# A change to a kernel

A Trainium2 kernel in Tile for eight cores. Each change is traced through the code before it is run; then its result is given, and at the end why.

## The inputs

From the reference program:

~~~python
D_MODEL = 1024
BATCH = 1
SEQ = 1024
DEPTH = 2
GRID_W = 64
CTX_LEN = 256
N_MIXERS = 2
HEAD_DIM = 64
N_HEADS = D_MODEL // HEAD_DIM
A_KV_HEADS = 4
A_GROUPS = N_HEADS // A_KV_HEADS
A_WINDOW = 128
A_BLOCK = 128
A_INNER = N_HEADS * HEAD_DIM
A_KV_DIM = A_KV_HEADS * HEAD_DIM
A_IN_DIM = 2 * A_INNER + 2 * A_KV_DIM
B_KH_MAX = 8
B_KW = 16
B_QW = 16
B_REG_W = 2 * B_KW
B_INNER = N_HEADS * HEAD_DIM
B_IN_DIM = 4 * B_INNER
ROPE_BASE = 10000.0
LN_EPS = 1e-5
NEG_INF = -1e30
DEEPNORM_ALPHA = (2.0 * DEPTH) ** 0.25
DEEPNORM_BETA = (8.0 * DEPTH) ** -0.25
N_LAYERS_A = (DEPTH + 1) // 2
N_LAYERS_B = DEPTH // 2
kernel_name = "hybrid_window_gqa_neighbourhood_diffusion_trunk"
_drawn_inputs = setup_float32
def setup_float32(seed: int = 0) -> dict:
    key = jax.random.key(0)
    ks = jax.random.split(key, 14)
    f32 = jnp.float32
    d = D_MODEL
    return {
        "x": jax.random.normal(ks[0], (BATCH, SEQ, d), f32),
        "c": jax.random.normal(ks[1], (BATCH, d), f32),
        "ctx": jax.random.normal(ks[2], (BATCH, CTX_LEN, d), f32),
        "c_ctx": jax.random.normal(ks[3], (d,), f32),
        "w_ada": jax.random.normal(ks[4], (DEPTH, d, 3 * d), f32) * d ** -0.5,
        "b_ada": 0.01 * jax.random.normal(ks[5], (DEPTH, 3 * d), f32),
        "ln_g": 1.0 + 0.05 * jax.random.normal(ks[6], (DEPTH, d), f32),
        "ln_b": 0.02 * jax.random.normal(ks[7], (DEPTH, d), f32),
        "a_w_in": jax.random.normal(ks[8], (N_LAYERS_A, d, A_IN_DIM), f32) * d ** -0.5,
        "a_w_out": jax.random.normal(ks[9], (N_LAYERS_A, A_INNER, d), f32) * (A_INNER ** -0.5 * DEEPNORM_BETA),
        "a_sink": 0.5 * jax.random.normal(ks[10], (N_LAYERS_A, N_HEADS), f32),
        "b_w_in": jax.random.normal(ks[11], (N_LAYERS_B, d, B_IN_DIM), f32) * d ** -0.5,
        "b_w_out": jax.random.normal(ks[12], (N_LAYERS_B, B_INNER, d), f32) * (B_INNER ** -0.5 * DEEPNORM_BETA),
        "b_rel_bias": 0.5 * jax.random.normal(ks[13], (N_LAYERS_B, N_HEADS, 2 * B_KH_MAX - 1, 2 * B_KW - 1), f32),
    }
def setup_float32(seed=0):
    import zlib
    import numpy as np
    out = dict(_drawn_inputs(seed))
    spreads = {}
    factors = {'b_ada': 8.0, 'a_sink': 34.269, 'b_rel_bias': 4.999, 'ctx': 2.826}
    for name, (base, spread) in spreads.items():
        noise = np.random.default_rng([zlib.crc32(name.encode()), seed]).standard_normal(out[name].shape)
        drawn = base * np.exp(spread * noise) if base else spread * noise
        out[name] = __import__('jax').numpy.asarray(drawn.astype(out[name].dtype))
    for name, factor in factors.items():
        out[name] = (out[name] * factor).astype(out[name].dtype)
    return out
def setup_inputs():
    return {k: jnp.asarray(v).astype(jnp.bfloat16) for k, v in setup_float32(0).items()}
~~~

## The kernel

This version passes the check below. Parts that the changes do not touch are left out, as marked.

~~~python
import math
import ml_dtypes
import numpy as np
import concourse.bass as bass
from concourse.libnrt import get_dma_mask_from_physical, logical_to_physical_core_id
from concourse.replica_groups import CoreAddress
from concourse import mybir
BF = mybir.dt.bfloat16
F32 = mybir.dt.float32
ACT = mybir.ActivationFunctionType
ALU = mybir.AluOpType
NPBF = ml_dtypes.bfloat16
GROUPS = [list(range(8))]
ALPHA = (2.0 * 2) ** 0.25
EPS = 1e-5
CORES = ("core_a", "core_b", "hbm")
CS = (0, 8, 24, 32)
TYPE = (0, 1, 1, 2)
OFF = (0, -8, -16)
NEG = -1e30
def input_shard_spec():
    return {
        "w_ada": (None, None, CORES),
        "b_ada": (None, CORES),
        "b_rel_bias": (None, CORES, None, None),
    }
def rope_tables():
    t = np.arange(1024)
    inv = 10000.0 ** (-np.arange(16) / 16.0)
    ang = np.zeros((64, 1024))
    for d in range(64):
        pos = (t // 64) if d < 32 else (t % 64)
        ang[d] = pos * inv[d % 16]
    ang = np.concatenate([ang, ang], 0)
    return np.cos(ang).astype(NPBF), np.sin(ang).astype(NPBF)
def rope_perm():
    m = np.zeros((128, 128), np.float32)
    for base in range(0, 128, 32):
        for i in range(16):
            m[base + 16 + i, base + i] = -1.0
            m[base + i, base + 16 + i] = 1.0
    return m.astype(NPBF)
def halo_masks():
    kl = np.arange(128)[:, None]
    ql = np.arange(128)[None, :]
    out = np.zeros((2, 128, 2, 128), np.float32)
    out[0, :, 0, :] = kl <= ql
    out[1, :, 1, :] = ql <= kl
    return out.astype(NPBF)
UNITS = ((0, 0, 8, 0, 0), (1, 0, 8, 1, 0), (3, 8, 8, 2, 0), (2, 8, 8, 3, 0), (2, 4, 4, 4, 0), (1, 8, 4, 4, 64))
# ... lines 51 to 66 left out
def ap_of(t, off, dims):
    base = t[:] if not isinstance(t, bass.AP) else t
    return bass.AP(base.tensor, base.offset + off, [list(base.ap[0])] + [list(d) for d in dims])
def kernel(tc, ins, outs):
    nc = tc.nc
    PE, V, S, G = nc.tensor, nc.vector, nc.scalar, nc.gpsimd
    SY = nc.sync
# ... lines 74 to 80 left out
    scr = nc.dram_tensor("scr_bias", (2, 640), BF)
    pid = SY.partition_id()
    kvh = pid // 2
    def ld(out, in_):
        return tc.keep_in_program_order(SY.dma_start(out=out, in_=in_))
    half = pid % 2
    with tc.sbuf_pool(name="sb", bufs=1) as sb, tc.psum_pool(name="ps", bufs=1) as ps:
        with tc.block(schedule_with_timeline_sim=True):
            def mm2(name="mm"):
                return ps.tile([128, 2, 512], F32, name=name, tag="mm", bufs=2)
            def pj(name="pj"):
                return ps.tile([128, 512], F32, name=name, tag="pj", bufs=3)
            def tp(name="tp"):
                return ps.tile([128, 1024], BF, name=name, tag="tp", bufs=1)
            cin = sb.tile([16, 128], BF, name="cin")
            ld(out=cin[0:8, :], in_=ins["c"][0, :].rearrange("(k p) -> k p", p=128))
            ld(out=cin[8:16, :], in_=ins["c_ctx"][:].rearrange("(k p) -> k p", p=128))
            ident = sb.tile([128, 128], BF, name="ident")
            ld(out=ident[:], in_=c_ident[:, :])
            wada = [sb.tile([128, 8, 384], BF, name=f"wada{i}", tag=f"wada{i}") for i in range(2)]
            ld(out=wada[0][:], in_=ins["w_ada"][0].rearrange("(k p) n -> p k n", p=128))
            oth = sb.tile([38, 128], BF, name="oth")
            ld(out=oth[0:6, :], in_=ins["b_ada"].rearrange("l (j p) -> (l j) p", p=128))
            xrt = sb.tile([128, 7, 1024], BF, name="xrt", tag="big1")
            wa = sb.tile([128, 8, 704], BF, name="wa", tag="wa")
            awin = ins["a_w_in"][0].rearrange("(k p) n -> p k n", p=128)
            def ldx(s, src):
                ld(out=xrt[:, s, :], in_=src)
            ld(out=wa[:, :, 0:64], in_=awin[:, :, bass.ds(kvh * 64 + 1024, 64)])
            for s in range(4):
                ldx(s, ins["x"][0, bass.ds(half * 512 + s * 128, 128), :])
            ct = sb.tile([16, 128], F32, name="ct")
            S.activation(ct[:], cin[:], ACT.Tanh, scale=0.5)
            csl = sb.tile([16, 128], BF, name="csl")
# ... lines 115 to 117 left out
            cT = sb.tile([128, 2, 8], BF, name="cT")
# ... lines 119 to 121 left out
            bada = sb.tile([128, 2, 3], F32, name="bada")
            V.tensor_copy(bada[:], cp2[:, 0:6].rearrange("p (l j) -> p l j", l=2))
            ma = [sb.tile([128, 8, 6], F32, name=f"ma{i}") for i in range(2)]
            ml = [sb.tile([128, 3, 2], F32, name=f"ml{i}") for i in range(2)]
            def ada(i):
                mp = pj("mp")
                for j in range(3):
                    for k in range(8):
                        PE.matmul(mp[:, 2 * j:2 * j + 2], wada[i][:, k, 128 * j:128 * j + 128], cT[:, :, k], start=(k == 0), stop=(k == 7))
                V.tensor_tensor(ml[i][:], mp[:, 0:6].rearrange("p (j v) -> p j v", j=3), bada[:, i, :].unsqueeze(2).to_broadcast([128, 3, 2]), ALU.add)
                with tc.collective(replica_groups=GROUPS, shared_outs=[ma[i][:]], sems=1) as cc:
                    inc = cc.remote_dma_broadcast_einops(ma[i][:], ml[i][:].rearrange("p j v -> p (j v)"), remote_sem=cc.sems[0], repeat="R p f -> S p R f")
                    cc.wait_inc(cc.sems[0], inc, acquire=[ma[i][:]])
                m = ma[i][:].rearrange("p r (j v) -> p (r j) v", v=2)
                return [m[:, 8 * j:8 * j + 8, :] for j in range(3)]
# ... lines 137 to 139 left out
            perm = sb.tile([128, 128], BF, name="perm")
            ld(out=perm[:], in_=c_perm[:, :])
            cos = sb.tile([128, 640], BF, name="cos", tag="s_cos")
            sin = sb.tile([128, 640], BF, name="sin", tag="s_sin")
# ... lines 144 to 152 left out
            bz = sb.tile([2, 640], BF, name="bz")
            V.memset(bz[:], 0.0)
            ld(out=bz[:, 64:529], in_=ins["b_rel_bias"][0].rearrange("h a b -> h (a b)"))
            hm = sb.tile([128, 2, 128], BF, name="hm")
            ld(out=hm[:].rearrange("p a n -> p (a n)"), in_=c_halo[bass.ds(half * 128, 128), :])
            sink = sb.tile([128, 4], BF, name="sink")
# ... lines 159 to 162 left out
            woa = sb.tile([128, 8, 1024], BF, name="woa", tag="woa")
            ld(out=woa[:], in_=ins["a_w_out"][0].rearrange("(k p) n -> p k n", p=128))
            def late_loads():
                mask = sb.tile([128, 3, 5, 128], BF, name="mask", tag="s_mask")
                V.tensor_scalar(mask[0:1, 0, 0, 0:1], ml[1][0:1, 0, 0:1], 0.0, None, ALU.mult)
                ld(out=mask[:], in_=c_mask[:, :].rearrange("p (t q n) -> p t q n", t=3, q=5))
                TT = sb.tile([128, 2, 376], BF, name="TT")
# ... lines 170 to 174 left out
                xo = sb.tile([128, 1024], BF, name="xo", tag="s_xo")
                ld(out=xo[0:64, :], in_=ins["x"][0, bass.ds(pid * 64, 64), :])
                ld(out=xo[64:128, :], in_=ins["x"][0, bass.ds(pid * 64 + 512, 64), :])
                co = sb.tile([32, 1024], BF, name="co")
                ld(out=co[0:16, :], in_=ins["ctx"][0, bass.ds(pid * 16, 16), :])
                ld(out=co[16:32, :], in_=ins["ctx"][0, bass.ds(pid * 16 + 128, 16), :])
                wb = sb.tile([128, 8, 512], BF, name="wb")
# ... lines 182 to 184 left out
                wob = sb.tile([128, 8, 1024], BF, name="wob")
# ... lines 186 to 188 left out
            xT = sb.tile([128, 8, 896], BF, name="xT", tag="big2")
            onep = sb.tile([128, 8, 2], F32, name="onep")
            shb = sb.tile([128, 8, 2], BF, name="shb")
            wv = [sb.tile([128, 8, 704], BF, name=f"wv{v}", tag=f"wv{v}") for v in range(2)]
            bq = sb.tile([128, 5, 2], F32, name="bq")
            bqs = sb.tile([128, 5, 2], F32, name="bqs")
            bv = sb.tile([128, 2, 64], F32, name="bv")
            qT = sb.tile([128, 2, 640], BF, name="qT", tag="s_qT")
            kT = sb.tile([128, 896], BF, name="kT", tag="s_kT")
            gs = sb.tile([128, 2, 640], BF, name="gs", tag="s_gs")
            va = sb.tile([128, 7, 65], BF, name="va")
            G.memset(va[:, :, 64:65], 1.0)
            qraw = sb.tile([128, 2, 512], BF, name="qraw", tag="s_qraw")
            kraw = sb.tile([128, 640], BF, name="kraw", tag="s_kraw")
            es = sb.tile([128, 4], F32, name="es")
            pcx = [sb.tile([128, 2, 2, 640], BF, name=f"pc{c}", tag=f"pc{c}") for c in range(2)]
            platt = sb.tile([128, 4, 2, 2, 384], BF, name="platt", tag="pl")
            plat = [platt[:, j] for j in range(4)]
            phl = sb.tile([128, 2, 2, 256], BF, name="phl")
            NX = 162
            oT = sb.tile([128, 8, NX], BF, name="oT", tag="s_oT")
            G.memset(oT[:, :, 160:162], 0.0)
            oTv = oT[:, :, 0:160].rearrange("p s (c n) -> p c s n", c=2)
            EB = sb.tile([128, 5, 2, 4, 128], BF, name="EB", tag="wv1")
            def warm(n, mov):
                w = mm2("warm")
                for _ in range(n):
                    PE.matmul(w[:, 0, :], ident[:], mov, start=True, stop=True)
            def xtr(b, eng, pool=None):
                t = tp("xt") if pool is None else ps.tile([128, 1024], BF, name="xt", tag="pj", bufs=3)
                for k in range(8):
                    PE.transpose(t[:, k * 128:(k + 1) * 128], xrt[:, b, k * 128:(k + 1) * 128], ident[:])
                def ev():
                    dst = xT[:, :, b * 128:(b + 1) * 128]
                    src = t[:].rearrange("p (k n) -> p k n", k=8)
                    if eng is S:
                        S.copy(dst, src)
                    else:
                        V.tensor_copy(dst, src)
                return ev
            def mod0(lo, hi, ks=8):
                for k in range(ks, 8):
                    S.activation(wv[0][:, k, lo:hi], wa[:, k, lo:hi], ACT.Copy, scale=onep[:, k, 0:1])
                for k in range(ks):
                    V.tensor_scalar(wv[0][:, k, lo:hi], wa[:, k, lo:hi], onep[:, k, 0:1], None, ALU.mult)
            def mod1(lo, hi):
                G.tensor_tensor(wv[1][:, :, lo:hi], wa[:, :, lo:hi], onep[:, :, 1:2].to_broadcast([128, 8, hi - lo]), ALU.mult)
            def bias(j0, j1):
                bp = pj("bp")
                for j in range(j0, j1):
                    for k in range(8):
                        PE.matmul(bp[:, 2 * j:2 * j + 2], wa[:, k, 128 * j:128 * j + 128], shb[:, k, :], start=(k == 0), stop=(k == 7))
                V.tensor_copy(bq[:, j0:j1, :], bp[:, 2 * j0:2 * j1].rearrange("p (j v) -> p j v", v=2))
                if j0 > 0:
                    V.tensor_scalar(bqs[:, j0:j1, :], bq[:, j0:j1, :], 0.125 if j0 == 1 else 0.5, None, ALU.mult)
            def bias_v():
                bvp = pj("bvp")
                for v in range(2):
                    for k in range(8):
                        PE.matmul(bvp[:, v * 64:v * 64 + 64], shb[:, k, v:v + 1].to_broadcast([128, 128]), wa[:, k, 640:704], start=(k == 0), stop=(k == 7))
                V.tensor_copy(bv[:], bvp[:, 0:128].rearrange("p (v n) -> p v n", v=2))
            def proj(j, o, n, v):
                p = pj()
                for k in range(8):
                    PE.matmul(p[:, 0:n], wv[v][:, k, 128 * j:128 * j + 128], xT[:, k, o:o + n], start=(k == 0), stop=(k == 7))
                return p
            def rope_mm(raw, n):
                rp = pj("rp")
                PE.matmul(rp[:, 0:n], perm[:], raw, start=True, stop=True)
                return rp
            def rope_dve(dst, raw, rp, co_, n):
                t2 = sb.tile([128, 512], BF, name="t2", tag="t2", bufs=2)
                V.tensor_tensor(t2[:, 0:n], raw, cos[:, co_:co_ + n], ALU.mult)
                t1 = sb.tile([128, 512], BF, name="t1", tag="t1", bufs=2)
                V.tensor_tensor(t1[:, 0:n], rp[:, 0:n], sin[:, co_:co_ + n], ALU.mult)
                V.tensor_tensor(dst, t1[:, 0:n], t2[:, 0:n], ALU.add)
            def vproj(s0, ns, v):
                vp = pj("vp")
                for b in range(ns):
                    for k in range(8):
                        PE.matmul(vp[:, b * 64:b * 64 + 64], xT[:, k, (s0 + b) * 128:(s0 + b + 1) * 128], wv[v][:, k, 640:704], start=(k == 0), stop=(k == 7))
                V.tensor_tensor(va[:, s0:s0 + ns, 0:64], vp[:, 0:ns * 64].rearrange("p (b n) -> p b n", b=ns),
                                bv[:, v:v + 1, :].to_broadcast([128, ns, 64]), ALU.add)
            def qctx(c):
                p = proj(1 + c, 512, 128, 1)
                S.activation(qT[:, c, 512:640], p[:, 0:128], ACT.Identity, bias=bqs[:, 1 + c, 1:2], scale=0.125)
            def gproj(o, n, v, c):
                p = proj(3 + c, o, n, v)
                th = sb.tile([128, 512], BF, name="th", tag="th", bufs=2)
                hb = sb.tile([128, 512], BF, name="hb", tag="hb", bufs=2)
                S.activation(th[:, 0:n], p[:, 0:n], ACT.Tanh, bias=bqs[:, 3 + c, v:v + 1], scale=0.5)
                V.tensor_scalar(hb[:, 0:n], p[:, 0:n], bq[:, 3 + c, v:v + 1], 0.5, ALU.add, ALU.mult)
                V.scalar_tensor_tensor(gs[:, c, o:o + n], th[:, 0:n], 1.0, hb[:, 0:n], ALU.add, ALU.mult)
            def sc(m, col, j, c, q0, n):
                for r in range(2):
                    PE.matmul(m[:, r, col:col + n], kT[64 * r:64 * r + 64, j * 128:j * 128 + 128], qT[64 * r:64 * r + 64, c, q0:q0 + n], start=True, stop=True)
            def sel(ap, upper):
                st = 1 if upper else -1
                G.affine_select(out=ap, in_=ap, compare_op=ALU.is_ge, fill=0.0, base=0, pattern=[[0, 2], [0, 2], [st, 128]], channel_multiplier=-st)
            def s_ctx(kb, c):
                m = mm2()
                sc(m, 0, 4 + kb, c, 0, 512)
                S.activation(pcx[kb][:, c, :, 0:512], m[:], ACT.Exp)
            def s_mid(j, c):
                m = mm2()
                sc(m, 0, j, c, (j - 1) * 128, 384)
                S.activation(plat[j][:, c, :, :], m[:, :, 0:384], ACT.Exp)
            def s_edge(j):
                m = mm2()
                q0 = 0 if j == 0 else 256
                lo = 128 if j == 0 else 0
                for c in range(2):
                    sc(m, c * 256, j, c, q0, 256)
                S.activation(plat[j][:, :, :, lo:lo + 256].transpose([0, 2, 1, 3]), m[:].rearrange("p r (c n) -> p r c n", c=2), ACT.Exp)
            def s_halo():
                m = mm2()
                for c in range(2):
                    sc(m, c * 256, 6, c, 384, 128)
                    sc(m, c * 256 + 128, 6, c, 0, 128)
                S.activation(phl[:].transpose([0, 2, 1, 3]), m[:].rearrange("p r (c n) -> p r c n", c=2), ACT.Exp)
            def s_ctxq():
                m = mm2()
                for kb in range(2):
                    for c in range(2):
                        sc(m, kb * 256 + c * 128, 4 + kb, c, 512, 128)
                for kb in range(2):
                    S.activation(pcx[kb][:, :, :, 512:640].transpose([0, 2, 1, 3]), m[:, :, kb * 256:kb * 256 + 256].rearrange("p r (c n) -> p r c n", c=2), ACT.Exp)
            def masks(j):
                if j > 0:
                    sel(plat[j][:, :, :, 0:128], True)
                if j < 3:
                    sel(plat[j][:, :, :, 256:384], False)
            def pv(b):
                op = pj("op")
                for c in range(2):
                    for r in range(2):
                        terms = [(pcx[kb][:, c, r, b * 128:b * 128 + 128], 4 + kb) for kb in range(2)]
                        if b < 4:
                            for j in range(max(b - 1, 0), min(b + 1, 3) + 1):
                                terms.append((plat[j][:, c, r, (b - j + 1) * 128:(b - j + 2) * 128], j))
                        if b == 3:
                            terms.append((phl[:, c, r, 0:128], 6))
                        if b == 0:
                            terms.append((phl[:, c, r, 128:256], 6))
                        rg = op[:, (c * 2 + r) * 65:(c * 2 + r) * 65 + 65]
                        for i, (lt, vi) in enumerate(terms):
                            PE.matmul(rg, lt, va[:, vi, :], start=(i == 0), stop=(i == len(terms) - 1))
                return op
            def den_o(op, esv):
                den = sb.tile([128, 4], F32, name="den", tag="den", bufs=2)
                o4 = op[:, 0:260].rearrange("p (a n) -> p a n", a=4)
                if esv is not None:
                    V.tensor_tensor(den[:], o4[:, :, 64], esv, ALU.add)
                    V.reciprocal(den[:], den[:])
                else:
                    V.reciprocal(den[:], o4[:, :, 64])
                return o4, den
            def mul_o(od):
                o4, den = od
                on = sb.tile([128, 2, 128], BF, name="on", tag="on", bufs=2)
                V.tensor_tensor(on[:].rearrange("p a (h n) -> p (a h) n", h=2), o4[:, :, 0:64], den[:].unsqueeze(2).to_broadcast([128, 4, 64]), ALU.mult)
                return on
            def tr_o(on):
                t = ps.tile([128, 256], BF, name="ot", tag="mm", bufs=2)
                for a in range(2):
                    PE.transpose(t[:, a * 128:a * 128 + 128], on[:, a, :], ident[:])
                return t
            def writeA(b, t):
                tv = t[:, 0:256]
                if b < 4:
                    V.tensor_tensor(oTv[:, :, 2 * b:2 * b + 2, 0:64], tv.rearrange("p (c s n) -> p c s n", c=2, s=2), gs[:, :, b * 128:b * 128 + 128].rearrange("p c (s n) -> p c s n", s=2), ALU.mult)
                else:
                    V.tensor_tensor(oTv[:, :, :, 64:80], tv.rearrange("p (c s n) -> p c s n", c=2, s=8), gs[:, :, 512:640].rearrange("p c (s n) -> p c s n", s=8), ALU.mult)
            with tc.manual_schedule(engines={mybir.EngineType.PE, mybir.EngineType.Activation, mybir.EngineType.DVE}):
                warm(5, ident[:].unsqueeze(1).to_broadcast([128, 4, 128]))
                ev0 = xtr(0, S)
                ev0()
# ... lines 366 to 370 left out
                ev3()
                V.tensor_scalar(onep[:], scaleA, 1.0, None, ALU.add)
                mod0(0, 128, 5)
                V.tensor_copy(shb[:], shiftA)
                mod1(0, 128)
                mod1(128, 384)
                mod1(384, 704)
                warm(3, xrt[:, 3, 0:512])
                mod0(128, 384)
                bias(0, 1)
# ... lines 381 to 426 left out
                lngb = sb.tile([128, 2, 2, 8], F32, name="lngb")
                V.tensor_copy(lngb[:], cp3[:, 6:38].rearrange("p (a l k) -> p a l k", a=2, l=2))
                lng, lnb = lngb[:, 0], lngb[:, 1]
                g1 = sb.tile([128, 8, 2], F32, name="g1")
                b1 = sb.tile([128, 8, 2], F32, name="b1")
                b1b = sb.tile([128, 8, 2], BF, name="b1b")
                onepB = sb.tile([128, 8, 2], F32, name="onepB")
                V.tensor_scalar(onepB[:], scaleB, 1.0, None, ALU.add)
                V.tensor_tensor(g1[:], onepB[:], lng[:, 0, :].unsqueeze(2).to_broadcast([128, 8, 2]), ALU.mult)
                V.tensor_tensor(b1[:], onepB[:], lnb[:, 0, :].unsqueeze(2).to_broadcast([128, 8, 2]), ALU.mult)
                V.tensor_tensor(b1b[:], b1[:], shiftB, ALU.add)
                gb = sb.tile([128, 8], BF, name="gb")
                V.tensor_copy(gb[:], gateB[:, :, 0])
                lga = sb.tile([128, 2, 8], F32, name="lga")
                V.tensor_scalar(lga[:], lngb[:, :, 0, :], ALPHA, None, ALU.mult)
                bb = sb.tile([128, 4, 2], F32, name="bb")
                bbs = sb.tile([128, 4, 2], F32, name="bbs")
                bvc = sb.tile([128, 128], F32, name="bvc")
                s_edge(0)
                masks(0)
                gproj(512, 128, 1, 0)
                gproj(512, 128, 1, 1)
                s_edge(3)
                masks(3)
                gproj(0, 512, 0, 0)
                qctx(0)
                qctx(1)
                s_halo()
                V.tensor_tensor(phl[:].rearrange("p c r n -> p (c r) n"), phl[:].rearrange("p c r n -> p (c r) n"), hm[:].rearrange("p a n -> p (a n)").unsqueeze(1).to_broadcast([128, 4, 256]), ALU.mult)
                gproj(0, 512, 0, 1)
                s_ctxq()
                op1 = pv(1)
                op2 = pv(2)
                on1 = mul_o(den_o(op1, es[:]))
                t1_ = tr_o(on1)
                op3 = pv(3)
                on2 = mul_o(den_o(op2, es[:]))
                t2_ = tr_o(on2)
                op0 = pv(0)
                d3 = den_o(op3, es[:])
                writeA(1, t1_)
                on3 = mul_o(d3)
                t3_ = tr_o(on3)
                op4 = pv(4)
                d0 = den_o(op0, es[:])
                writeA(2, t2_)
                on0 = mul_o(d0)
                bbp = pj("bbp")
                for j in range(2):
                    for k in range(8):
                        PE.matmul(bbp[:, 2 * j:2 * j + 2], wb[:, k, 128 * j:128 * j + 128], b1b[:, k, :], start=(k == 0), stop=(k == 7))
                t0_ = tr_o(on0)
                d4 = den_o(op4, es[:])
                writeA(3, t3_)
                on4 = mul_o(d4)
                for j in range(2, 4):
                    for k in range(8):
                        PE.matmul(bbp[:, 2 * j:2 * j + 2], wb[:, k, 128 * j:128 * j + 128], b1b[:, k, :], start=(k == 0), stop=(k == 7))
                t4_ = tr_o(on4)
                for k in range(8):
                    PE.matmul(bbp[:, 128:256], b1b[:, k, 1:2].to_broadcast([128, 128]), wb[:, k, 256:384], start=(k == 0), stop=(k == 7))
                wbc = sb.tile([128, 8, 256], BF, name="wbc", tag="wbc")
                for k in range(8):
                    S.activation(wbc[:, k, :], wb[:, k, 128:384], ACT.Copy, scale=g1[:, k, 1:2])
                writeA(0, t0_)
                writeA(4, t4_)
                EBA = sb.tile([128, 5, 2, 3, 128], BF, name="EBA", tag="big1")
                for ty in range(3):
                    for g, r0, nr, u, col in UNITS:
                        f0 = (4 * g - r0 + 7) * 31 + OFF[ty] + 31
                        src = ap_of(TT, f0, [[376, 2], [-31, nr], [-1, 16]])
                        mk = mask[:, ty, u, col:col + 16 * nr].rearrange("p (r c) -> p r c", r=nr).unsqueeze(1).to_broadcast([128, 2, nr, 16])
                        dst = EBA[:, u, :, ty, col:col + 16 * nr].rearrange("p h (r c) -> p h r c", r=nr)
                        G.tensor_tensor(dst, src, mk, ALU.add)
                EBv = EB[:].rearrange("p u h n q -> p (u h) n q")
                EBAv = EBA[:].rearrange("p u h n q -> p (u h) n q")
                S.activation(EBv[:, :, 0:2, :], EBAv[:, :, 0:2, :], ACT.Exp)
                S.activation(EBv[:, :, 3, :], EBAv[:, :, 2, :], ACT.Exp)
                oall = sb.tile([128, 8, NX], BF, name="oall")
                with tc.collective(replica_groups=GROUPS, shared_outs=[oall[:]], sems=1) as cc:
                    inc = cc.remote_dma_broadcast_einops(oall[:], oT[:], remote_sem=cc.sems[0], rearrange="R p S f -> S p R f")
                    cc.wait_inc(cc.sems[0], inc, acquire=[oall[:]])
                gT = sb.tile([128, 8, 80], BF, name="gT")
                G.tensor_copy(gT[:, :, 0:64], gateA[:, :, 0:1].to_broadcast([128, 8, 64]))
                G.tensor_copy(gT[:, :, 64:80], gateA[:, :, 1:2].to_broadcast([128, 8, 16]))
                ones = sb.tile([128, 128], BF, name="ones")
                G.memset(ones[:], 1.0 / 1024.0)
                mhalf = sb.tile([128, 1], F32, name="mhalf")
                G.memset(mhalf[:], -0.5)
                axT = sb.tile([128, 2, 8, 80], BF, name="axT")
# ... lines 517 to 531 left out
                rows = sb.tile([128, 2, 1024], BF, name="rows", tag="s_mask")
                ld(out=rows[:, 0, :], in_=ins["ln_g"][1:2, :].to_broadcast([128, 1024]))
                ld(out=rows[:, 1, :], in_=ins["ln_b"][1:2, :].to_broadcast([128, 1024]))
                grow = sb.tile([128, 1024], BF, name="grow", tag="s_xo")
# ... lines 536 to 541 left out
                z = sb.tile([128, 2, 8, 80], BF, name="z")
                zq = sb.tile([128, 2, 8, 80], BF, name="zq")
                zn = sb.tile([128, 2, 8, 80], BF, name="zn")
                ug = [sb.tile([128, 2, 8, 320], BF, name="ug0", tag="big1"), sb.tile([128, 1, 8, 640], BF, name="ug1", tag="big2")]
                def outp(t, c0, nc_):
                    yp = pj("yp")
                    for c4 in range(nc_):
                        c = c0 + c4
                        for kc in range(8):
                            PE.matmul(yp[:, c4 * 80:c4 * 80 + 80], woa[:, kc, c * 128:c * 128 + 128], oall[:, 2 * (kc // 2) + t, (kc % 2) * 80:(kc % 2) * 80 + 80], start=(kc == 0), stop=(kc == 7))
                    sl = slice(c0, c0 + nc_)
                    V.tensor_tensor(z[:, t, sl, :], yp[:, 0:80 * nc_].rearrange("p (c n) -> p c n", c=nc_), gT[:, sl, :], ALU.mult)
                    V.tensor_tensor(z[:, t, sl, :], z[:, t, sl, :], axT[:, t, sl, :], ALU.add)
                    return lambda: S.activation(zq[:, t, sl, :], z[:, t, sl, :], ACT.Square)
                def stats(t):
                    sa = ps.tile([128, 512], F32, name="sa", tag="tp", bufs=1)
                    for c in range(8):
                        PE.matmul(sa[0:80, 0:1], z[:, t, c, :], ones[:, 0:1], start=(c == 0), stop=(c == 7))
                    mt = sb.tile([80, 4], F32, name=f"mt{t}")
                    V.tensor_copy(mt[:, 0:1], sa[0:80, 0:1])
                    V.tensor_scalar(mt[:, 2:3], mt[:, 0:1], mt[:, 0:1], EPS, ALU.mult, ALU.subtract)
                    sq = pj("sq")
                    for c in range(8):
                        PE.matmul(sq[0:80, 0:1], zq[:, t, c, :], ones[:, 0:1], start=(c == 0), stop=(c == 7))
                    V.tensor_tensor(mt[:, 3:4], sq[0:80, 0:1], mt[:, 2:3], ALU.subtract)
                    rt = sb.tile([80, 1], BF, name=f"rt{t}")
                    G.tensor_tensor(rt[:], mt[:, 3:4], mhalf[0:80, 0:1], ALU.pow)
                    st = pj("st")
                    for c in range(8):
                        PE.matmul(st[:, 0:80], ones[:], z[:, t, c, :], start=(c == 0), stop=(c == 7))
                    mu = sb.tile([128, 80], BF, name=f"mu{t}")
                    S.copy(mu[:], st[:, 0:80])
                    for hf in range(2):
                        sl = slice(4 * hf, 4 * hf + 4)
                        V.tensor_tensor(zn[:, t, sl], z[:, t, sl], mu[:].unsqueeze(1).to_broadcast([128, 4, 80]), ALU.subtract)
                    return rt
                def norm(t, rt):
                    rb = pj("rb")
                    PE.matmul(rb[:, 0:80], rt[:, 0:1].to_broadcast([80, 128]), ident[0:80, 0:80], start=True, stop=True)
                    rstd = sb.tile([128, 80], BF, name=f"rstd{t}")
                    S.copy(rstd[:], rb[:, 0:80])
                    for hf in range(2):
                        sl = slice(4 * hf, 4 * hf + 4)
                        V.tensor_tensor(zn[:, t, sl], zn[:, t, sl], rstd[:].unsqueeze(1).to_broadcast([128, 4, 80]), ALU.mult)
                outp(0, 0, 4)()
                outp(0, 4, 2)()
                outp(0, 6, 2)()
                rt0 = stats(0)
                norm(0, rt0)
                outp(1, 0, 4)()
                outp(1, 4, 4)()
                pieces = [(ug[0][:, 0], zn[:, 0, 0:4]), (ug[0][:, 1], zn[:, 0, 4:8]), (ug[1][:, 0], zn[:, 1])]
                with tc.collective(replica_groups=GROUPS, shared_outs=[ug[0][:], ug[1][:]], sems=3) as cc:
                    incs = []
                    for i, (dst, src) in enumerate(pieces):
                        if i == 2:
                            rt1 = stats(1)
                            warm(4, z[:, 0].rearrange("p c n -> p (c n)")[:, 0:512])
                            norm(1, rt1)
                        incs.append(cc.remote_dma_broadcast_einops(dst, src.rearrange("p c n -> p (c n)"), remote_sem=cc.sems[i], repeat="R p f -> S p R f"))
                    for i, (dst, src) in enumerate(pieces):
                        cc.wait_inc(cc.sems[i], incs[i], acquire=[dst])
                warm(1, z[:, 0].rearrange("p c n -> p (c n)")[:, 0:512])
                def uch(f, k):
                    if f == 0:
                        return ug[0][:, k // 4, :, (k % 4) * 80:(k % 4) * 80 + 80]
                    return ug[1][:, 0, :, k * 80:k * 80 + 80]
                for k in range(8):
                    V.tensor_tensor(wob[:, k, :], wob[:, k, :], grow[:], ALU.mult)
                h1 = sb.tile([128, 8, 2, 64], BF, name="h1", tag="s_oT")
                for c in range(8):
                    G.tensor_scalar(h1[:, c, :, :], zn[:, :, c, 0:64], lga[:, 0, c:c + 1], lga[:, 1, c:c + 1], ALU.mult, ALU.add)
                qB = sb.tile([128, 4, 16, 16], BF, name="qB", tag="s_cos")
                kB = sb.tile([128, 256], BF, name="kB")
                kreg = sb.tile([128, 4, 16, 32], BF, name="kreg", tag="wada0")
                vTB = sb.tile([128, 4, 16, 32], BF, name="vTB", tag="wada1")
                vT = sb.tile([128, 16, 64], BF, name="vT")
                gsB = sb.tile([128, 4, 16, 16], BF, name="gsB", tag="s_sin")
                vreg = sb.tile([128, 18, 2, 65], BF, name="vreg", tag="wa")
                G.memset(vreg[:, :, :, 64:65], 1.0)
                oTB = sb.tile([128, 8, 2, 64], BF, name="oTB", tag="s_qraw")
                pcB = [sb.tile([128, 2, 2, 4, 128], BF, name=f"pcB{c}", tag=f"pc{c}") for c in range(2)]
                PU = sb.tile([128, 4, 2, 4, 128], BF, name="PU", tag="pl")
                PZ = sb.tile([128, 2, 4, 256], BF, name="PZ", tag="wv0")
                G.memset(PZ[:, :, :, 0:64], 0.0)
                G.memset(PZ[:, :, :, 192:256], 0.0)
                def projB(p, f, j, k0, k1):
                    for k in range(k0, k1):
                        PE.matmul(p, wb[:, k, 128 * j:128 * j + 128], uch(f, k)[:, :, 0:64], start=(k == 0), stop=(k == 7))
                def ev_q(p, f):
                    S.activation(qB[:, :, 8 * f:8 * f + 8, :].transpose([0, 2, 1, 3]), p.rearrange("p (r n c) -> p r n c", r=8, n=4), ACT.Identity, scale=0.125, bias=bbs[:, 0, 0:1])
                def ev_k(p, f):
                    for a in range(2):
                        V.tensor_scalar(kreg[:, 2 * a:2 * a + 2, 8 * f:8 * f + 8, :], ap_of(p, CS[2 * a], [[8, 2], [64, 8], [1, 32]]), bb[:, 1, 0:1], None, ALU.add)
                def ev_v(p, f):
                    S.activation(vT[:, 8 * f:8 * f + 8, :].rearrange("p r c -> p (r c)"), p, ACT.Identity, bias=bb[:, 2, 0:1])
                    for a in range(2):
                        G.tensor_copy(vTB[:, 2 * a:2 * a + 2, 8 * f:8 * f + 8, :], ap_of(vT, 512 * f + CS[2 * a], [[8, 2], [64, 8], [1, 32]]))
                def ev_g(p, f):
                    pr = p.rearrange("p (r n c) -> p r n c", r=8, n=4)
                    th = sb.tile([128, 512], BF, name="th", tag="th", bufs=2)
                    S.activation(th[:].rearrange("p (n r c) -> p r n c", n=4, r=8), pr, ACT.Tanh, bias=bbs[:, 3, 0:1], scale=0.5)
                    hb = sb.tile([128, 512], BF, name="hb", tag="hb", bufs=2)
                    V.tensor_scalar(hb[:].rearrange("p (n r c) -> p r n c", n=4, r=8), pr, bb[:, 3, 0:1], 0.5, ALU.add, ALU.mult)
                    return lambda: V.scalar_tensor_tensor(gsB[:, :, 8 * f:8 * f + 8, :].rearrange("p n r c -> p n (r c)"), th[:].rearrange("p (n x) -> p n x", n=4), 1.0, hb[:].rearrange("p (n x) -> p n x", n=4), ALU.add, ALU.mult)
                def ctx_k(f):
                    p = pj("ck")
                    for k in range(8):
                        PE.matmul(p[:, 0:128], wbc[:, k, 0:128], uch(f, k)[:, :, 64:80], start=(k == 0), stop=(k == 7))
                    V.tensor_scalar(kB[:, 128 * f:128 * f + 128], p[:, 0:128], bb[:, 1, 1:2], None, ALU.add)
                ucx = sb.tile([128, 8, 256], BF, name="ucx", tag="s_ucx")
                for hh in range(2):
                    G.tensor_copy(ucx[:, 4 * hh:4 * hh + 4, 0:128].rearrange("p k (r t) -> p k r t", r=8), ug[0][:, hh].rearrange("p r (k t) -> p k r t", k=4)[:, :, :, 64:80])
                G.tensor_copy(ucx[:, :, 128:256].rearrange("p k (r t) -> p k r t", r=8), ug[1][:, 0].rearrange("p r (k t) -> p k r t", k=8)[:, :, :, 64:80])
                def ctx_v(f):
                    vp = pj("vp")
                    for k in range(8):
                        PE.matmul(vp[:, 0:128], ucx[:, k, 128 * f:128 * f + 128], wbc[:, k, 128:256], start=(k == 0), stop=(k == 7))
                    V.tensor_tensor(vreg[:, 16 + f, :, 0:64], vp[:, 0:128].rearrange("p (h n) -> p h n", h=2), bvc[:].rearrange("p (h n) -> p h n", h=2), ALU.add)
                def u_ctx(c, f):
                    m = mm2()
                    for h in range(2):
                        PE.matmul(m[:, h, :], kB[64 * h:64 * h + 64, 128 * c:128 * c + 128], qB[64 * h:64 * h + 64, :, 8 * f:8 * f + 8, :].rearrange("p n r c -> p n (r c)"), start=True, stop=True)
                    S.activation(pcB[c][:, :, f, :, :].rearrange("p h n q -> p h (n q)"), m[:], ACT.Exp)
                def u_reg(u):
                    m = mm2()
                    for g, r0, nr, u_, col in UNITS:
                        if u_ != u:
                            continue
                        for n in range(4):
                            for h in range(2):
                                PE.matmul(m[:, h, n * 128 + col:n * 128 + col + 16 * nr], kreg[64 * h:64 * h + 64, n, 4 * g:4 * g + 4, :].rearrange("p r c -> p (r c)"),
                                          qB[64 * h:64 * h + 64, n, r0:r0 + nr, :].rearrange("p r c -> p (r c)"), start=True, stop=True)
                    if u < 4:
                        dst = PU[:, u].rearrange("p h n q -> p h (n q)")
                        S.activation(dst, m[:], ACT.Exp)
                        return lambda: V.tensor_tensor(dst, dst, EB[:, u].rearrange("p h n q -> p h (n q)"), ALU.mult)
                    dst = PZ[:, :, :, 64:192]
                    S.activation(dst, m[:].rearrange("p h (n q) -> p h n q", n=4), ACT.Exp)
                    return lambda: V.tensor_tensor(dst, dst, EB[:, u], ALU.mult)
                def vtr(g):
                    t = tp("vt")
                    for n in range(4):
                        PE.transpose(t[:, n * 128:n * 128 + 128], vTB[:, n, 4 * g:4 * g + 4, :].rearrange("p r c -> p (r c)"), ident[:])
                    return lambda: V.tensor_copy(vreg[:, 4 * g:4 * g + 4, :, 0:64], t[:, 0:512].rearrange("p (n h d) -> p n h d", n=4, h=2))
                def pvB(a, n0):
                    op = pj("op")
                    for i_, n in enumerate((n0, n0 + 1)):
                        for h in range(2):
                            terms = [(pcB[c][:, h, a, n, :], 16 + c) for c in range(2)]
                            if a == 0:
                                terms = [(PU[:, 0, h, n, :], n), (PU[:, 1, h, n, :], 4 + n), (PZ[:, h, n, 0:128], 8 + n)] + terms
                            else:
                                terms = [(PU[:, 3, h, n, :], 8 + n), (PU[:, 2, h, n, :], 12 + n), (PZ[:, h, n, 128:256], 4 + n)] + terms
                            r = op[:, (i_ * 2 + h) * 65:(i_ * 2 + h) * 65 + 65]
                            for i, (lt, vi) in enumerate(terms):
                                PE.matmul(r, lt, vreg[:, vi, h, :], start=(i == 0), stop=(i == len(terms) - 1))
                    return op
                def writeB(a, n0, t):
                    V.tensor_tensor(oTB[:, :, a, 16 * n0:16 * n0 + 32].rearrange("p s (n c) -> p n s c", n=2), t[:, 0:256].rearrange("p (n s c) -> p n s c", n=2, s=8), gsB[:, n0:n0 + 2, 8 * a:8 * a + 8, :], ALU.mult)
                acc = {1: pj("ak")[:], 0: pj("aq")[:], 2: pj("av")[:], 3: mm2("ag")[:, 0, :]}
                for j in (1, 0, 2, 3):
                    projB(acc[j], 0, j, 0, 4)
                projB(acc[1], 0, 1, 4, 8)
                ev_k(acc[1], 0)
                projB(acc[0], 0, 0, 4, 8)
                ev_q(acc[0], 0)
                projB(acc[2], 0, 2, 4, 8)
                ev_v(acc[2], 0)
                projB(acc[3], 0, 3, 4, 8)
                g0 = ev_g(acc[3], 0)
                m0 = u_reg(0)
                ctx_k(0)
                g0()
                ctx_v(0)
                m0()
                m1 = u_reg(1)
                pk = pj("pk")[:]
                projB(pk, 1, 1, 0, 8)
                ev_k(pk, 1)
                m1()
                u_ctx(0, 0)
                pq = pj("pq")[:]
                projB(pq, 1, 0, 0, 8)
                ev_q(pq, 1)
                vc0 = vtr(0)
                vc0()
                ctx_k(1)
                m2 = u_reg(2)
                pv_ = pj("pv")[:]
                projB(pv_, 1, 2, 0, 4)
                m2()
                m3 = u_reg(3)
                u_ctx(1, 0)
                projB(pv_, 1, 2, 4, 8)
                m3()
                ev_v(pv_, 1)
                u_ctx(0, 1)
                pg = pj("pg")[:]
                projB(pg, 1, 3, 0, 4)
                m4 = u_reg(4)
                projB(pg, 1, 3, 4, 8)
                m4()
                vc1 = vtr(1)
                vc1()
                g1_ = ev_g(pg, 1)
                u_ctx(1, 1)
                ctx_v(1)
                vc2 = vtr(2)
                vc2()
                g1_()
                vc3 = vtr(3)
                vc3()
                op0 = pvB(0, 0)
                op1 = pvB(0, 2)
                on0 = mul_o(den_o(op0, None))
                t0_ = tr_o(on0)
                op2 = pvB(1, 0)
                d1 = den_o(op1, None)
                on1 = mul_o(d1)
                t1_ = tr_o(on1)
                op3 = pvB(1, 2)
                d2 = den_o(op2, None)
                writeB(0, 0, t0_)
                on2 = mul_o(d2)
                t2_ = tr_o(on2)
                d3 = den_o(op3, None)
                writeB(0, 2, t1_)
                on3 = mul_o(d3)
                t3_ = tr_o(on3)
                writeB(1, 0, t2_)
                writeB(1, 2, t3_)
            oallB = sb.tile([128, 8, 128], BF, name="oallB", tag="s_kraw")
            with tc.collective(replica_groups=GROUPS, shared_outs=[oallB[:]], sems=1) as cc:
                inc = cc.remote_dma_broadcast_einops(oallB[:], oTB[:].rearrange("p s t c -> p s (t c)"), remote_sem=cc.sems[0], rearrange="R p S f -> S p R f")
                cc.wait_inc(cc.sems[0], inc, acquire=[oallB[:]])
            with tc.manual_schedule(engines={mybir.EngineType.PE, mybir.EngineType.Activation, mybir.EngineType.DVE}):
                hn = sb.tile([128, 1024], BF, name="hn", tag="s_qT")
                xs = sb.tile([128, 512], BF, name="xs", tag="s_kT")
                tz = sb.tile([128, 512], F32, name="tz", tag="s_ucx")
                st6 = sb.tile([128, 2, 6], F32, name="st6")
                mv = sb.tile([128, 4], F32, name="mv")
# ... lines 784 to 800 left out
        hg = sb.tile([128, 2, 8, 512], BF, name="hg", tag="woa")
        V.tensor_tensor(hn[:, 512:1024], xs[:], rows[:, 1, 512:1024], ALU.add)
        with tc.collective(replica_groups=GROUPS, shared_outs=[hg[:]], sems=4) as cc:
            for arm in tc.SwitchCoreId([mybir.EngineType.Pool], n=128):
# ... lines 805 to 811 left out
                if r == 0:
                    for g in range(2):
                        for hf in range(2):
                            cc.wait_inc(cc.sems[2 * g + hf], sum(m.bit_count() for m in masks[4 * g:4 * g + 4]), acquire=[hg[:, hf, 4 * g:4 * g + 4, :]])
        ov = outs[0][0].rearrange("(t r p) (h n) -> t h p r n", t=2, r=8, h=2)
        with tc.If(pid == 0):
# ... lines 818 to 822 left out
~~~

## The check

Each version is built for the chip and then run in the instruction-level simulator with its race detector on. The run must end, and the outputs must be finite and agree with the reference within bounds. A version can fail by a data race, a semaphore race, a deadlock, NaN or inf, wrong values, a read of memory that it has not written, or a refusal by the build. The simulator fills memory that was never written with NaN and refuses most reads of bytes that still belong to an earlier tile. Tile gives a tile its slot at its first write; tiles of one tag take their slots in the order in which the code first writes them, while other ready work may be reordered; a deadlock over slots is found when the kernel is built.

## Change 1, to the kernel above

~~~diff
--- before.py
+++ after.py
@@ -272,13 +272,16 @@
             def qctx(c):
                 p = proj(1 + c, 512, 128, 1)
                 S.activation(qT[:, c, 512:640], p[:, 0:128], ACT.Identity, bias=bqs[:, 1 + c, 1:2], scale=0.125)
-            def gproj(o, n, v, c):
+            def gproj(o, n, v, c, later=False):
                 p = proj(3 + c, o, n, v)
                 th = sb.tile([128, 512], BF, name="th", tag="th", bufs=2)
                 hb = sb.tile([128, 512], BF, name="hb", tag="hb", bufs=2)
                 S.activation(th[:, 0:n], p[:, 0:n], ACT.Tanh, bias=bqs[:, 3 + c, v:v + 1], scale=0.5)
                 V.tensor_scalar(hb[:, 0:n], p[:, 0:n], bq[:, 3 + c, v:v + 1], 0.5, ALU.add, ALU.mult)
-                V.scalar_tensor_tensor(gs[:, c, o:o + n], th[:, 0:n], 1.0, hb[:, 0:n], ALU.add, ALU.mult)
+                fin = lambda: V.scalar_tensor_tensor(gs[:, c, o:o + n], th[:, 0:n], 1.0, hb[:, 0:n], ALU.add, ALU.mult)
+                if later:
+                    return fin
+                fin()
             def sc(m, col, j, c, q0, n):
                 for r in range(2):
                     PE.matmul(m[:, r, col:col + n], kT[64 * r:64 * r + 64, j * 128:j * 128 + 128], qT[64 * r:64 * r + 64, c, q0:q0 + n], start=True, stop=True)
@@ -334,7 +337,9 @@
                         for i, (lt, vi) in enumerate(terms):
                             PE.matmul(rg, lt, va[:, vi, :], start=(i == 0), stop=(i == len(terms) - 1))
                 return op
+            nden = [0]
             def den_o(op, esv):
+                nden[0] += 1
                 den = sb.tile([128, 4], F32, name="den", tag="den", bufs=2)
                 o4 = op[:, 0:260].rearrange("p (a n) -> p a n", a=4)
                 if esv is not None:
@@ -349,7 +354,7 @@
                 V.tensor_tensor(on[:].rearrange("p a (h n) -> p (a h) n", h=2), o4[:, :, 0:64], den[:].unsqueeze(2).to_broadcast([128, 4, 64]), ALU.mult)
                 return on
             def tr_o(on):
-                t = ps.tile([128, 256], BF, name="ot", tag="mm", bufs=2)
+                t = ps.tile([128, 256], BF, name="ot", tag="mm" if nden[0] % 2 else "tp", bufs=2 if nden[0] % 2 else 1)
                 for a in range(2):
                     PE.transpose(t[:, a * 128:a * 128 + 128], on[:, a, :], ident[:])
                 return t
@@ -453,29 +458,30 @@
                 qctx(1)
                 s_halo()
                 V.tensor_tensor(phl[:].rearrange("p c r n -> p (c r) n"), phl[:].rearrange("p c r n -> p (c r) n"), hm[:].rearrange("p a n -> p (a n)").unsqueeze(1).to_broadcast([128, 4, 256]), ALU.mult)
-                gproj(0, 512, 0, 1)
                 s_ctxq()
                 op1 = pv(1)
+                on1 = mul_o(den_o(op1, es[:]))
                 op2 = pv(2)
-                on1 = mul_o(den_o(op1, es[:]))
+                on2 = mul_o(den_o(op2, es[:]))
+                gfin = gproj(0, 512, 0, 1, True)
                 t1_ = tr_o(on1)
+                t2_ = tr_o(on2)
                 op3 = pv(3)
-                on2 = mul_o(den_o(op2, es[:]))
-                t2_ = tr_o(on2)
+                d3 = den_o(op3, es[:])
+                gfin()
+                on3 = mul_o(d3)
                 op0 = pv(0)
-                d3 = den_o(op3, es[:])
+                t3_ = tr_o(on3)
+                d0 = den_o(op0, es[:])
                 writeA(1, t1_)
-                on3 = mul_o(d3)
-                t3_ = tr_o(on3)
+                on0 = mul_o(d0)
                 op4 = pv(4)
-                d0 = den_o(op0, es[:])
-                writeA(2, t2_)
-                on0 = mul_o(d0)
                 bbp = pj("bbp")
                 for j in range(2):
                     for k in range(8):
                         PE.matmul(bbp[:, 2 * j:2 * j + 2], wb[:, k, 128 * j:128 * j + 128], b1b[:, k, :], start=(k == 0), stop=(k == 7))
                 t0_ = tr_o(on0)
+                writeA(2, t2_)
                 d4 = den_o(op4, es[:])
                 writeA(3, t3_)
                 on4 = mul_o(d4)
@@ -587,27 +593,38 @@
                 outp(0, 4, 2)()
                 outp(0, 6, 2)()
                 rt0 = stats(0)
+                warm(2, z[:, 0].rearrange("p c n -> p (c n)")[:, 0:512])
                 norm(0, rt0)
                 outp(1, 0, 4)()
                 outp(1, 4, 4)()
                 pieces = [(ug[0][:, 0], zn[:, 0, 0:4]), (ug[0][:, 1], zn[:, 0, 4:8]), (ug[1][:, 0], zn[:, 1])]
                 with tc.collective(replica_groups=GROUPS, shared_outs=[ug[0][:], ug[1][:]], sems=3) as cc:
                     incs = []
-                    for i, (dst, src) in enumerate(pieces):
-                        if i == 2:
-                            rt1 = stats(1)
-                            warm(4, z[:, 0].rearrange("p c n -> p (c n)")[:, 0:512])
-                            norm(1, rt1)
+                    def bc(i):
+                        dst, src = pieces[i]
                         incs.append(cc.remote_dma_broadcast_einops(dst, src.rearrange("p c n -> p (c n)"), remote_sem=cc.sems[i], repeat="R p f -> S p R f"))
-                    for i, (dst, src) in enumerate(pieces):
-                        cc.wait_inc(cc.sems[i], incs[i], acquire=[dst])
-                warm(1, z[:, 0].rearrange("p c n -> p (c n)")[:, 0:512])
-                def uch(f, k):
-                    if f == 0:
-                        return ug[0][:, k // 4, :, (k % 4) * 80:(k % 4) * 80 + 80]
-                    return ug[1][:, 0, :, k * 80:k * 80 + 80]
-                for k in range(8):
-                    V.tensor_tensor(wob[:, k, :], wob[:, k, :], grow[:], ALU.mult)
+                    def uch(f, k):
+                        if f == 0:
+                            return ug[0][:, k // 4, :, (k % 4) * 80:(k % 4) * 80 + 80]
+                        return ug[1][:, 0, :, k * 80:k * 80 + 80]
+                    def projB(p, f, j, k0, k1):
+                        for k in range(k0, k1):
+                            PE.matmul(p, wb[:, k, 128 * j:128 * j + 128], uch(f, k)[:, :, 0:64], start=(k == 0), stop=(k == 7))
+                    bc(0)
+                    bc(1)
+                    rt1 = stats(1)
+                    warm(2, z[:, 0].rearrange("p c n -> p (c n)")[:, 0:512])
+                    cc.wait_inc(cc.sems[0], incs[0], acquire=[pieces[0][0]])
+                    acc = {1: mm2("ak")[:, 0, :]}
+                    projB(acc[1], 0, 1, 0, 4)
+                    norm(1, rt1)
+                    bc(2)
+                    cc.wait_inc(cc.sems[1], incs[1], acquire=[pieces[1][0]])
+                    cc.wait_inc(cc.sems[2], incs[2], acquire=[pieces[2][0]])
+                def fold(k0, k1):
+                    for k in range(k0, k1):
+                        V.tensor_tensor(wob[:, k, :], wob[:, k, :], grow[:], ALU.mult)
+                fold(0, 4)
                 h1 = sb.tile([128, 8, 2, 64], BF, name="h1", tag="s_oT")
                 for c in range(8):
                     G.tensor_scalar(h1[:, c, :, :], zn[:, :, c, 0:64], lga[:, 0, c:c + 1], lga[:, 1, c:c + 1], ALU.mult, ALU.add)
@@ -625,9 +642,6 @@
                 PZ = sb.tile([128, 2, 4, 256], BF, name="PZ", tag="wv0")
                 G.memset(PZ[:, :, :, 0:64], 0.0)
                 G.memset(PZ[:, :, :, 192:256], 0.0)
-                def projB(p, f, j, k0, k1):
-                    for k in range(k0, k1):
-                        PE.matmul(p, wb[:, k, 128 * j:128 * j + 128], uch(f, k)[:, :, 0:64], start=(k == 0), stop=(k == 7))
                 def ev_q(p, f):
                     S.activation(qB[:, :, 8 * f:8 * f + 8, :].transpose([0, 2, 1, 3]), p.rearrange("p (r n c) -> p r n c", r=8, n=4), ACT.Identity, scale=0.125, bias=bbs[:, 0, 0:1])
                 def ev_k(p, f):
@@ -699,8 +713,8 @@
                     return op
                 def writeB(a, n0, t):
                     V.tensor_tensor(oTB[:, :, a, 16 * n0:16 * n0 + 32].rearrange("p s (n c) -> p n s c", n=2), t[:, 0:256].rearrange("p (n s c) -> p n s c", n=2, s=8), gsB[:, n0:n0 + 2, 8 * a:8 * a + 8, :], ALU.mult)
-                acc = {1: pj("ak")[:], 0: pj("aq")[:], 2: pj("av")[:], 3: mm2("ag")[:, 0, :]}
-                for j in (1, 0, 2, 3):
+                acc.update({0: pj("aq")[:], 2: pj("av")[:], 3: pj("ag")[:]})
+                for j in (0, 2, 3):
                     projB(acc[j], 0, j, 0, 4)
                 projB(acc[1], 0, 1, 4, 8)
                 ev_k(acc[1], 0)
@@ -720,6 +734,7 @@
                 projB(pk, 1, 1, 0, 8)
                 ev_k(pk, 1)
                 m1()
+                fold(4, 5)
                 u_ctx(0, 0)
                 pq = pj("pq")[:]
                 projB(pq, 1, 0, 0, 8)
@@ -727,14 +742,19 @@
                 vc0 = vtr(0)
                 vc0()
                 ctx_k(1)
+                fold(5, 6)
                 m2 = u_reg(2)
+                vc1 = vtr(1)
+                vc1()
                 pv_ = pj("pv")[:]
                 projB(pv_, 1, 2, 0, 4)
                 m2()
+                fold(6, 7)
                 m3 = u_reg(3)
                 u_ctx(1, 0)
                 projB(pv_, 1, 2, 4, 8)
                 m3()
+                fold(7, 8)
                 ev_v(pv_, 1)
                 u_ctx(0, 1)
                 pg = pj("pg")[:]
@@ -742,8 +762,6 @@
                 m4 = u_reg(4)
                 projB(pg, 1, 3, 4, 8)
                 m4()
-                vc1 = vtr(1)
-                vc1()
                 g1_ = ev_g(pg, 1)
                 u_ctx(1, 1)
                 ctx_v(1)
~~~

### Trace

1. Hunks, in order.
 - `gproj` gains `later`. With it set, the last VectorE write of `gs[:, c, o:o+n]` is returned as `fin`. It touches tags `pj`, `th` and `hb`.
 - `nden = [0]` is new, and `den_o` adds one per call.
 - `tr_o` takes `ot` from tag `mm` (bufs=2) when `nden[0]` is odd, and from `tp` (bufs=1) when it is even.
 - The attention A tail is reordered: `on1`, `on2`, `gproj(0, 512, 0, 1, True)`, then `t1_`, `t2_`, `pv(3)`, and so on.
 - `warm(2, ...)` is added after `stats(0)`.
 - The three broadcasts become `bc(i)`. `uch` and `projB` move up, and `projB(acc[1], 0, 1, 0, 4)` runs inside the collective after the wait on `cc.sems[0]`.
 - The `wob` scaling becomes `fold`, run in five calls.
 - `acc[1]` moves to tag `mm`, and `acc[3]` moves to tag `pj`.
 - `vtr(1)` and its copy move up to just after `u_reg(2)`.

2. `gproj(..., True)`. Does anything overwrite `th` or `hb` before `gfin()`? Both tags have two slots, and no printed `gproj` or `ev_g` call comes between the two. `hb` is written on VectorE ahead of `gfin` and `th` by ScalarE, both tracked by Tile. The first reader of `gs[:, 1, 0:512]` is `writeA(1, t1_)`, which is written after `gfin()`. This closes.

3. PSUM space. `mm` is two tiles of two banks, `pj` three of one and `tp` one of one: 4 + 3 + 1 = 8 banks, all that the Trainium skill's PSUM page gives. The new `ot` is 256 bf16 = 512 bytes, inside the `tp` slot of 1024 bf16 = 2048 bytes. No bank is added.

4. Values of `nden[0]` in attention A. `den_o` needs an `op` from `pv`, and the five `pv` calls of A are all printed, so the count starts at 0 at `op1`.
 - `on1 = mul_o(den_o(op1, es[:]))`: count 1.
 - `on2 = mul_o(den_o(op2, es[:]))`: count 2.
 - `t1_ = tr_o(on1)`: 2 is even, so `tp`.
 - `t2_ = tr_o(on2)`: still 2, so `tp` again.
 - `d3` makes it 3, so `t3_` takes `mm`. `d0` makes it 4, so `t0_` takes `tp`. `d4` makes it 5, so `t4_` takes `mm`.

 So `t1_` and `t2_` are two live tiles in a tag with one slot.

5. Can `t1_` be released in time for `t2_`? Its only reader is `writeA(1, t1_)`, so the first transpose of `t2_` must wait for that VectorE instruction. The block is under `tc.manual_schedule(engines={PE, Activation, DVE})`, whose name and engine set are taken to mean that these engines keep the written order.

 TensorE order: `pv(1)`, `pv(2)`, the `gproj` matmuls, `t1_` transposes, `t2_` transposes, `pv(3)`, `pv(0)`, `t3_`, ...

 VectorE order: `on1`, `on2`, the `hb` write, `d3 = den_o(op3, es[:])`, `gfin()`, `on3`, `d0 = den_o(op0, es[:])`, `writeA(1, t1_)`, ...

 `d3` reads `op3`, which `pv(3)` writes. `pv(3)` sits behind the `t2_` transposes on TensorE. Those wait for the `tp` slot, hence for `writeA(1, t1_)`, which sits behind `d3` on VectorE. The chain is `t2_` → `writeA(1)` → `d3` → `pv(3)` → `t2_`, a closed cycle.

6. Does something open the cycle? TensorE's reorder window, by the Trainium skill's TensorE page, only pulls LDWEIGHTS ahead while matmuls stay in program order, and VectorE is strict FIFO; so the chip opens nothing. Tile could open it only by moving `writeA(1)` ahead of `d3`, or `pv(3)` ahead of `t2_`. Data would allow either: `writeA(1)` needs only `t1_` and `gs`, and `pv(3)` needs a `pj` slot that `on1` has already freed. The manual schedule stands against both moves. Neither `bufs=1` nor the count of 2 leaves a second slot. In the old code `t1_` and `t2_` sat in `mm` with two slots, so `pv(0)` and `d3` could run before any release of an `ot` tile was needed. The finding stands.

7. Rest of A. `t3_` in `mm` takes a slot freed by ScalarE's `Exp` reads in `s_halo` and `s_ctxq`. `t0_` in `tp` needs `t2_` released by `writeA(2, t2_)`. On VectorE that follows `on0` and needs nothing from `t0_`, so no second cycle lies there. `t4_` takes the other `mm` slot.

8. `pj` in A. `op1`, `op2` and the `gproj` tile fill three slots. `op3` takes the slot of `op1`, whose last read is `on1`. `op0` takes that of `op2`, freed by `on2`. `op4` needs the `gproj` tile freed by its `Tanh` and `hb` reads. `bbp` needs `op3` freed by `on3`. All of these releases lie earlier on their engines.

9. The collective. `projB(acc[1], 0, 1, 0, 4)` reads `uch(0, k)` for k = 0..3, which is `ug[0][:, 0]` only (`k // 4` = 0). That is exactly `pieces[0][0]`, acquired by the wait on `cc.sems[0]`. Could a core wait for a peer that has not sent? `bc(0)` and `bc(1)` precede the first wait in the code on every core, and `bc(2)` needs only `norm(1)` of its own core plus that one wait. Chunks 4..7 are read after the wait on `cc.sems[1]`. Each semaphore has one broadcast and one wait.

10. `acc`. `ak` holds one `mm` slot from the collective until `ev_k(acc[1], 0)`, and the earlier `warm` tiles have no later reader. `aq`, `av` and `ag` fill `pj` after `rb` of `norm(1)` is read by `S.copy`. `u_reg(0)` uses the other `mm` slot, and `ctx_k(0)` follows the reads by `ev_q`. No cycle. The k = 0 matmul alone starts each accumulator. `ak` sits in its own bank, so the later `start=True` of the other accumulators clears no bits there.

11. `fold`. Calls (0,4), (4,5), (5,6), (6,7) and (7,8) scale each k of 0..7 once, and the printed B section does not read `wob` in between.

12. `vtr(1)` reads `vTB[:, n, 4:8]`. `ev_v(acc[2], 0)` writes rows 0..7 for both `a`, before it, and `vc0()` frees the `tp` slot. In B, `t0_` comes at count 6 (`tp`), `t1_` at 7 (`mm`), `t2_` at 8 (`tp`) and `t3_` at 9 (`mm`). `t2_` needs `writeB(0, 0, t0_)`, which precedes `on2` on VectorE. This closes, and it shows that alternation works only with one `tr_o` per `den_o`.

13. Weighing. One fault was found: two consecutive `tr_o` calls share count 2 and both demand the single `tp` slot, while the release lies behind work that the second one blocks. It holds on every run so long as TensorE and VectorE keep the written order. No value or race fault comes before it. A slot deadlock of this kind should be found when the kernel is built. The remaining doubt is how strictly `manual_schedule` fixes the order. The forecast is a deadlock.

Verdict before the run: it deadlocks (chance of passing: 5 in 100).

### Result

The version deadlocked.

~~~text
concourse.bass_interp.DeadlockException: Deadlock detected!
Tile ot_813 (needed by I-814, InstMatmult from kernel.py::359) is waiting for a slot of tag 'tp' of pool 'ps' (bufs=1); all of that tag's slots are held by ot_810.
If the tiles on a line above must be live at the same time, raise bufs= for their tag or give some of them another tag.
Core 0, ins I-815, InstMatmult from kernel.py::359 deadlocked waiting for instruction I-814, InstMatmult from kernel.py::359 to start in instruction I-815
Core 0, ins I-817, InstMatmult from kernel.py::338 deadlocked waiting for instruction I-815, InstMatmult from kernel.py::359 to start in instruction I-817
Core 0, ins I-818, InstMatmult from kernel.py::338 deadlocked waiting for instruction I-817, InstMatmult from kernel.py::338 to start in instruction I-818
Core 0, ins I-819, InstMatmult from kernel.py::338 deadlocked waiting for instruction I-818, InstMatmult from kernel.py::338 to start in instruction I-819
Core 0, ins I-824, InstMatmult from kernel.py::338 deadlocked waiting for instruction I-821, InstMatmult from kernels/tile_own_2
~~~

## Trying a fix

Steps 4 and 5 found this fault: `ot_813` is `t2_`, wanting the one `tp` slot that `ot_810`, `t1_`, holds. I-814 and I-815 are its transposes; I-817 to I-819 are likely `pv(3)` behind them. The message is cut at I-824. Counting belongs in `tr_o`.

~~~diff
--- before.py
+++ after.py
@@ -340,5 +340,4 @@
             nden = [0]
             def den_o(op, esv):
-                nden[0] += 1
                 den = sb.tile([128, 4], F32, name="den", tag="den", bufs=2)
                 o4 = op[:, 0:260].rearrange("p (a n) -> p a n", a=4)
@@ -355,4 +354,5 @@
                 return on
             def tr_o(on):
+                nden[0] += 1
                 t = ps.tile([128, 256], BF, name="ot", tag="mm" if nden[0] % 2 else "tp", bufs=2 if nden[0] % 2 else 1)
                 for a in range(2):
~~~

The counts 1 to 5 now give `t1_` `mm`, `t2_` `tp`, `t3_` `mm`, `t0_` `tp`, `t4_` `mm`, so `pv(3)` and `d3` need no release of an `ot` tile. `t0_` waits for `writeA(2, t2_)`, behind `on0` only; `t4_` waits for an `mm` slot that `writeA(1, t1_)` frees. In B the counts 6 to 9 keep their tags. PSUM stays at 8 banks. The untested read of `ug[0]` inside the collective is the main remaining risk. Chance of passing: 86 in 100.

The patched version passed the check.

The pass confirms that counting in `tr_o` opens the slot cycle and that nothing it hid fails this check; the patched version was not run on a chip. The patch cures the fault for the check and keeps the whole change. `t0_` still waits for `writeA(2, t2_)`, as in the change. Passing those same tags at each call of `tr_o` would give the same tiles. No run tested the hunks one by one.

## Why change 1 failed

A tile needs a free slot of its tag at its first write. Where every slot is then held, the release it needs never comes if, in the kept engine order, it stands behind work that waits for something queued after that write. The rule is from the check's description, the message and the order kept under `tc.manual_schedule`. Before the change every `ot` tile was in `mm` with two slots, and `writeA(1, t1_)` stood ahead of `on3`, which the third tile's transposes need anyway.

On a chip. The build stops while the instructions are being ordered, so no program exists and nothing reaches a chip.

The trace in hindsight. The forecast was right: steps 4 and 5 decided the case, and the result bears both out.

It also settles the doubt of step 13: the kept order of TensorE and VectorE was strict enough to close the cycle. The printed lines of the message show TensorE's side only; VectorE's side is from the code. Steps 5 and 6 took that order from the name `tc.manual_schedule` and its engine set, a reading the result supports.

The build stopped before anything in steps 9 to 12 could be tested. The patched version keeps those lines and passed, so they hold under this check. The tags that step 12 gives for B stay the same too: counting `tr_o` calls also gives 6 to 9 there. The last remark of step 12 is not the right condition: attention A also has one `tr_o` per `den_o`, five of each, and still fails. With the counter in `den_o`, the tags alternate only where an odd number of `den_o` calls lies between two successive `tr_o` calls.

To carry over. When a helper picks a pool tag from a counter, work out the counter's value at each call of the helper in the new order. Where a new tile finds every slot of its tag held, check that the release it needs does not wait for work queued after the new tile's first write.
